# A change to a kernel

A Trainium2 kernel in raw Bass. Each change is traced through the code before it is run; then its result is given, and at the end why.

## The inputs

From the reference program:

~~~python
D_MODEL = 1024
BATCH = 1
SEQ = 1024
DEPTH = 1
GRID_W = 64
EPS = 1e-6
D_MIX = D_MODEL
NA_HEAD_DIM = 64
NA_WIDTH = D_MIX // 2
NA_HEADS = NA_WIDTH // NA_HEAD_DIM
NA_KH = 8
NA_KW = 16
DN_HEAD_DIM = 128
DN_WIDTH = D_MIX - NA_WIDTH
DN_HEADS = DN_WIDTH // DN_HEAD_DIM
DN_CONV = 5
DN_CHUNK = 64
IN_SIZES = (NA_WIDTH,) * 4 + (DN_WIDTH,) * 4 + (DN_HEADS,) * 4
D_IN = sum(IN_SIZES)
MIX_WIDTH = D_MODEL
FNET_WIDTH = MIX_WIDTH // 2
FNET_GROUPS = 4
FNET_GROUP_DIM = FNET_WIDTH // FNET_GROUPS
HEAD_DIM = 64
N_Q_HEADS = (MIX_WIDTH - FNET_WIDTH) // HEAD_DIM
N_KV_HEADS = 2
GQA_GROUP = N_Q_HEADS // N_KV_HEADS
ATTN_WIDTH = N_Q_HEADS * HEAD_DIM
KV_WIDTH = N_KV_HEADS * HEAD_DIM
IN_WIDTH = FNET_WIDTH + ATTN_WIDTH + 2 * KV_WIDTH
D_FF = 2752
AXIS_DIM = HEAD_DIM // 2
ROPE_THETA = 10000.0
Q_BLOCK = 128
_drawn_inputs = setup_inputs
def setup_inputs(seed=0):
    out = dict(first_inputs(seed))
    for name, value in second_inputs(seed + 1).items():
        if name != "x":
            out[name + "_2"] = value
    return out
def setup_inputs(seed=0):
    import zlib
    import numpy as np
    out = dict(_drawn_inputs(seed))
    spreads = {}
    factors = {'norm_w': 4.018,
     'qk_gain_q': 8.0,
     'qk_gain_k': 8.0,
     'rpb': 24.357,
     'dn_norm_w': 6.159,
     'ffn1_norm_2': 2.84,
     'mix_norm_2': 2.731,
     'fnet_b_2': 40.096,
     'q_norm_2': 8.0,
     'k_norm_2': 8.0,
     'ffn2_norm_2': 10.456}
    for name, (base, spread) in spreads.items():
        noise = np.random.default_rng([zlib.crc32(name.encode()), seed]).standard_normal(out[name].shape)
        drawn = base * np.exp(spread * noise) if base else spread * noise
        out[name] = __import__('jax').numpy.asarray(drawn.astype(out[name].dtype))
    for name, factor in factors.items():
        out[name] = (out[name] * factor).astype(out[name].dtype)
    return out
~~~

## The kernel

This version passes the check below. Parts that the changes do not touch are left out, as marked.

~~~python
import itertools
import numpy as np
from contextlib import ExitStack
L = 1024
D = 1024
KC = D // 128
FF = 2752
FT = 22
GROUPS = [4, 4, 4, 4, 3, 3]
EPS = 1e-6
N_INPROJ = 33
NEG = -1.0e30
# ... lines 13 to 17 left out
    at = 0
# ... lines 19 to 28 left out
    def up(self, key):
        self.n[0] += self.step
        if self.counting:
            assert key not in self.value, key
            self.value[key] = self.n[0]
        return self.sem, self.step
# ... lines 35 to 42 left out
class Hand:
    def __init__(self, e):
        self.e, self.seen = e, {}
    def wait_ge(self, sig, key):
        if self.e is None:
            return
        v = sig.value[key]
        if v > self.seen.get(id(sig.n), 0):
            self.e.wait_ge(sig.sem, v)
            self.seen[id(sig.n)] = v
# ... lines 53 to 60 left out
        self.bufs, self.at = bufs, {}
# ... lines 62 to 67 left out
        before, self.until[i], self.at[key] = self.until[i], until, i
# ... lines 69 to 71 left out
def build(nc, A):
    import concourse.bass as bass
    from concourse import mybir
    F = mybir.dt.float32
# ... lines 76 to 79 left out
    MUL, ADD, SUB, MAX = ALU.mult, ALU.add, ALU.subtract, ALU.max
# ... lines 81 to 83 left out
    def sig(name, step=1):
        s = Sig(top.enter_context(nc.semaphore(name)), step)
        sigs.append(s)
        return s
# ... lines 88 to 121 left out
    X = sb(top, [128, KC, L])
    NR, NS, AHEAD = 4, 3, 2
# ... lines 124 to 139 left out
        I_.cv, I_.t1, I_.t2, I_.t3, I_.rf, I_.tk, I_.rs = (sb(st, [128, L]) for _ in range(7))
        I_.nA, I_.rows = sb(st, [64, 1]), sb(st, [64, 128])
    def attention_buffers(st, T, pair_keys):
        T.P = [sb(st, [128, L]) for _ in range(2)]
        T.PT = [(sb(st, [128, pair_keys, 256], R), sb(st, [128, pair_keys, 256], R)) for _ in range(2)]
        T.nmx = [sb(st, [128, 2]) for _ in range(4)]
        T.rec, T.rec2 = sb(st, [128, L]), sb(st, [128, L])
# ... lines 147 to 152 left out
        N_.one, N_.zero = sb(st, [128, 8, 64]), sb(st, [128, 8, 64])
        attention_buffers(st, N_, 6)
    pre.close()
    D_ = Tiles()
    with ExitStack() as st:
        D_.dm = sb(st, [128, 4, 128])
        D_.R, D_.X, D_.Y, D_.D = ([[sb(st, [128, L]) for _ in range(2)] for _ in range(4)] for _ in range(4))
# ... lines 160 to 162 left out
    B_ = Tiles()
    bb = ExitStack()
    B_.raw, B_.sp = weight_buffers(bb)
    B_.acc, B_.sq, B_.rs = (sb(bb, [128, L]) for _ in range(3))
    pair = ExitStack()
    B_.H, B_.Lo = sb(pair, [128, KC, L], R), sb(pair, [128, KC, L], R)
    F1 = Tiles()
    with ExitStack() as st:
        F1.AB = [(sb(st, [128, L], R), sb(st, [128, L], R)) for _ in range(5)]
        F1.sg, F1.ab = sb(st, [128, L]), [sb(st, [128, L]) for _ in range(2)]
# ... lines 173 to 183 left out
    B_.gq = sb(bb, [128, 4, L])
# ... lines 185 to 208 left out
    def mm3(e, out, a, b, start, stop):
        (ah, al), (bh, bl) = a, b
        e.matmul(out, ah, bh, start=start, stop=False)
        e.matmul(out, ah, bl, start=False, stop=False)
        return e.matmul(out, al, bh, start=False, stop=stop)
# ... lines 214 to 216 left out
    def act(e, out, in_, fn, scale=1.0, bias=None):
        if fn in (ACT.Exp, ACT.Ln) and table[0] != "lnexp":
            table[0] = "lnexp"
            e.preload_act_table_set("natural_log_exp_and_others")
        elif fn == ACT.Silu:
            table[0] = "silu"
        if bias is None:
            return e.activation(out, in_, fn, scale=scale)
        return e.activation(out, in_, fn, scale=scale, bias=bias)
# ... lines 226 to 245 left out
    w_hi, w_lo, w_used = sig("w_hi"), sig("w_lo"), sig("w_used")
# ... lines 247 to 251 left out
    def act_weights(e, w, n):
        w.wait_ge(w_load[n % NR], n)
        if n >= NS:
            w.wait_ge(w_used, n - NS)
        T = bufs_of(n)
        act(e, T.sp[n % NS][0][:], T.raw[n % NR][:], ACT.Copy).then_inc(*w_hi.up(n))
    def pool_weights(e, w, n):
        w.wait_ge(w_hi, n)
        T = bufs_of(n)
        hi, lo = T.sp[n % NS]
        e.tensor_tensor(lo[:], T.raw[n % NR][:], hi[:].bitcast(F), SUB).then_inc(*w_lo.up(n))
    def weights_of(n):
        hi, lo = bufs_of(n).sp[n % NS]
        return hi, lo
    def pe_half(e, w, n, out, half, H, Lo, ready, order=tuple(range(KC))):
        hi, lo = weights_of(n)
# ... lines 268 to 294 left out
    def pe_inproj(e, w):
        def factor(buf, before):
# ... lines 297 to 310 left out
        for n in steps_in:
# ... lines 312 to 328 left out
            if n < N_INPROJ:
                pe_half(e, w, n, slot(n % 3), 1, I_.H, I_.Lo, ready).then_inc(*w_used.up(n))
# ... lines 331 to 359 left out
    def dve_inproj(e, w):
        for k in range(KC):
            w.wait_ge(p_hi, k)
            e.scalar_tensor_tensor(I_.Lo[:, k, :], X[:, k, :], NH("norm1", k), I_.H[:, k, :].bitcast(F), MUL,
                                   SUB).then_inc(*p_lo.up(k))
# ... lines 365 to 376 left out
        def factor(out, n, eps):
# ... lines 378 to 406 left out
        def gates_3():
# ... lines 408 to 416 left out
            e.tensor_tensor(ed[:], total, G[:], SUB).then_inc(*p_gd.up("ed"))
        for n in steps_in:
# ... lines 419 to 427 left out
            if 0 <= m < N_INPROJ:
# ... lines 429 to 431 left out
                w.wait_ge(w_used, m)
# ... lines 433 to 440 left out
                e.tensor_tensor(y_of(m), slot(m % 3), I_.rs[:], MUL).then_inc(*p_y.up(m))
# ... lines 442 to 465 left out
    def act_inproj(e, w):
        for n in range(3):
            act_weights(e, w, n)
        for k in range(KC):
            w.wait_ge(x_in[k], k)
            act(e, I_.H[:, k, :], X[:, k, :], ACT.Copy, scale=NH("norm1", k)).then_inc(*p_hi.up(k))
# ... lines 472 to 477 left out
        def factor(out, n, scale, eps):
# ... lines 479 to 498 left out
        for n in steps_in:
# ... lines 500 to 506 left out
            if kind_of(m) == "silu":
                w.wait_ge(p_y, m)
                act(e, y_of(m), y_of(m), ACT.Silu).then_inc(*p_silu.up(m))
            if conved(m):
                w.wait_ge(p_conv, (m, 4))
                act(e, y_of(m), I_.cv[:], ACT.Silu).then_inc(*p_silu.up(m))
# ... lines 513 to 534 left out
            for m, turned in ((n - 2, kind_of(n - 2) in ("v", "dv")), (n - 3, kind_of(n - 3) == "dk")):
                if turned:
# ... lines 537 to 539 left out
                    act(e, I_.tk[:], slot(3), ACT.Copy).then_inc(*p_tk.up(m))
# ... lines 541 to 595 left out
        def __init__(self, i, c, j, t, nk, k0, base, b0=0):
# ... lines 597 to 613 left out
    def pe_attention(e, w, S, operands, aside):
        T, units = S.T, S.units
        n = len(units)
        for i in range(n + 2):
# ... lines 618 to 639 left out
            if i >= 2 and i % 2:
# ... lines 641 to 648 left out
                w.wait_ge(S.lo, (i - 2, u.banks[-1]))
# ... lines 650 to 666 left out
    def act_attention(e, w, S, aside):
        T, units = S.T, S.units
        n = len(units)
        for i in range(n + 7):
# ... lines 671 to 676 left out
            if 1 <= i <= n:
# ... lines 678 to 681 left out
                for c0 in u.banks:
                    w.wait_ge(S.turn, (i - 1, c0))
                    src, hi, lo = turned(u, c0, S.tring[i - 1, c0], *T.PT[two % 2])
                    act(e, hi, src, ACT.Copy).then_inc(*S.hi.up((i - 1, c0)))
# ... lines 686 to 703 left out
    def dve_attention(e, w, S, out, before, aside):
        T, units = S.T, S.units
# ... lines 706 to 711 left out
        for i in range(n + 7):
# ... lines 713 to 735 left out
            if 1 <= i <= n:
                u = units[i - 1]
                for c0 in u.banks:
                    src, hi, lo = turned(u, c0, S.tring[i - 1, c0], *T.PT[(i - 1) // 2 % 2])
                    w.wait_ge(S.hi, (i - 1, c0))
                    e.tensor_tensor(lo, src, hi.bitcast(F), SUB).then_inc(*S.lo.up((i - 1, c0)))
# ... lines 742 to 783 left out
        two = lambda V: V[:].rearrange("p t j (h n) -> p t (j h) n", h=2)[:, :, 0:4:3, :]
# ... lines 785 to 787 left out
    def act_na(e, w):
        def prep(i):
            for c, x in na_prep.get(i, []):
                src, hi, lo = na_places(c, x)
# ... lines 792 to 794 left out
                act(e, hi, src, ACT.Copy).then_inc(*na_hi.up((c, x)))
# ... lines 796 to 803 left out
    def pool_na(e, w):
        for i in range(-1, len(na_units) + 7):
            for c, x in na_prep.get(i, []):
                src, hi, lo = na_places(c, x)
                w.wait_ge(na_hi, (c, x))
                e.tensor_tensor(lo, src, hi.bitcast(F), SUB).then_inc(*na_lo.up((c, x)))
# ... lines 810 to 875 left out
    def pe_delta(e, w):
# ... lines 877 to 931 left out
        def scan(b, r, between):
            for n in range(8):
# ... lines 934 to 960 left out
                for a, h, d in cs:
# ... lines 962 to 967 left out
                    e.matmul(p[:, 128:256], D_.D[h][d][:, c], vn_of(a), start=True, stop=True).then_inc(*s_po.up(key))
# ... lines 969 to 994 left out
    def dve_delta(e, w):
# ... lines 996 to 1002 left out
        def matrices(h):
# ... lines 1004 to 1007 left out
            for d in range(2):
                w.wait_ge(d_qk, h)
                e.tensor_tensor(D_.D[h][d][:], slots_d["qk", h], D_.D[h][d][:], MUL).then_inc(*d_in.up((h, d)))
        def blocks(b):
# ... lines 1012 to 1018 left out
            for j in range(31):
# ... lines 1020 to 1025 left out
                e.tensor_tensor(Wb[:, 0:n, n:32], Wb[:, 0:n, n:32], tmp_b[:, 0:n, 0:k], SUB).then_inc(*i_sub.up((b, j)))
                yield
        def level(b, unit, r):
# ... lines 1029 to 1044 left out
            if what == "XY" or d == 1:
                w.wait_ge(l_x, key)
                e.tensor_tensor(X_[:], X_[:], r[("x",) + key], SUB).then_inc(*l_x1.up(key))
            if what == "XY" or d == 0:
                w.wait_ge(l_y, key)
                e.tensor_tensor(Y_[:], Y_[:], r[("y",) + key], SUB).then_inc(*l_y1.up(key))
# ... lines 1051 to 1084 left out
        def finish(h, part):
            O, var, aux, rs = D_.X[h][0], D_.var[h][:, 0:8], D_.var[h][:, 8:16], D_.var[h][:, 16:24]
# ... lines 1087 to 1089 left out
            elif part == 1:
                w.wait_ge(o_sq, h)
                e.tensor_reduce(var, v8(D_.D[h][0]), AX, ADD).then_inc(*o_var.up(h))
            elif part == 2:
# ... lines 1094 to 1097 left out
                e.scalar_tensor_tensor(rs, aux, -3.0, rs, ADD, MUL).then_inc(*o_f1.up(h))
                w.wait_ge(o_f1, h)
                e.tensor_tensor(v8(O[:]), v8(O[:]), bcl(rs), MUL).then_inc(*o_n.up(h))
# ... lines 1101 to 1130 left out
    def act_delta(e, w):
        def decays(h):
            for d in range(2):
                w.wait_ge(d_diff, (h, d))
                act(e, D_.D[h][d][:], D_.D[h][d][:], ACT.Exp).then_inc(*d_exp.up((h, d)))
        def backward(h):
            w.wait_ge(d_tr, h)
            act(e, D_.R[h][1][:], slots_d["tr", h], ACT.Copy).then_inc(*d_r1.up(h))
        def first_x(b):
            for a in range(4):
                h, d = chain(b, a)
                w.wait_ge(d_xt, (h, d))
                act(e, D_.X[h][d][:], slots_d["xt", h, d], ACT.Copy).then_inc(*d_x0.up((h, d)))
        def level(b, unit):
# ... lines 1145 to 1147 left out
            if what == "P" and l == 1:
                w.wait_ge(l_p, (h, d, 1))
                w.wait_ge(kt_load[h % 3], h)
                for t in range(8):
                    m = act(e, D_.R[h][d][:, tok[t]], X[:, kt_at[h], tok[t]], ACT.Copy, scale=ed[:, t, hd:hd + 1])
                m.then_inc(*d_kd.up((h, d)))
            if what == "F":
                w.wait_ge(*((l_y1, (h, d, 1)) if d == 0 else (l_x1, (h, d, 1))))
                for t in range(8):
                    m = act(e, T_of(h, d)[:, tok[t]], T_of(h, d)[:, tok[t]], ACT.Copy, scale=beta[:, t, hd:hd + 1])
                m.then_inc(*d_tb.up((h, d)))
        def scan(b, r, between):
            for n in range(8):
                between(2 * n)
                for a in range(4):
# ... lines 1163 to 1165 left out
                    act(e, vn_of(a), r[("2",) + key][:, 0:128], ACT.Copy).then_inc(*s_vn.up(key))
                between(2 * n + 1)
                for a in range(4):
                    h, d = chain(b, a)
                    key, t, hd = (h, d, n), n if d == 0 else 7 - n, hd_of(h, d)
                    if n:
                        w.wait_ge(s_po, key)
                        act(e, O_at(h, d)[:, tok[t]], r[("o",) + key][:, 0:128], ACT.Copy,
                            scale=eg[:, t, hd:hd + 1]).then_inc(*s_oa.up(key))
        def finish(h, part):
            aux, rs = D_.var[h][:, 8:16], D_.var[h][:, 16:24]
            if part == 0:
                w.wait_ge(o_add, h)
                act(e, D_.D[h][0][:], D_.X[h][0][:], ACT.Square).then_inc(*o_sq.up(h))
            else:
# ... lines 1181 to 1183 left out
                act(e, rs, aux, ACT.Exp, scale=-0.5).then_inc(*o_rs.up(h))
                w.wait_ge(o_rs, h)
                act(e, aux, rs, ACT.Square, scale=float(np.sqrt(1.0 / 128))).then_inc(*o_rs2.up(h))
# ... lines 1187 to 1205 left out
    def pool_delta(e, w):
        def scaled_decays(h):
            for d in range(2):
                w.wait_ge(d_exp, (h, d))
                w.wait_ge(brow_load[d], h)
                e.tensor_tensor(D_.R[h][d][:], D_.D[h][d][:], brow[d], MUL).then_inc(*d_db.up((h, d)))
        def zeros(h):
            for d in range(2):
                e.memset(D_.Y[h][d][:], 0.0).then_inc(*d_zero.up((h, d)))
        zeros(0)
        scaled_decays(0)
        zeros(1)
        scaled_decays(1)
        scaled_decays(2)
        zeros(2)
        scaled_decays(3)
        zeros(3)
    def sp_delta(e, w):
# ... lines 1224 to 1240 left out
        def gather(b):
            for a in range(4):
                h, d = chain(b, a)
                w.wait_ge(*((d_mt, (h, d)) if d == 0 else (d_r1, h)))
                for i in range(4):
                    k = slice(32 * i, 32 * i + 32)
# ... lines 1247 to 1253 left out
        def blocks_out(b):
# ... lines 1255 to 1257 left out
            for a in range(4):
                h, d = chain(b, a)
                w.wait_ge(d_zero, (h, d))
                for i in range(4):
                    k = slice(32 * i, 32 * i + 32)
# ... lines 1263 to 1286 left out
        for h in range(3):
            kt(h)
        blocks_in(1)
        blocks_out(1)
        kt(3)
        for h in range(4):
            q_again(h)
        z(0)
        z(1)
        w.wait_ge(s_po, (0, 1, 7))
        e.dma_start(X[:, 2, :], na_d[2]).then_inc(*na_back[2].up("back"))
        for h in (2, 3):
            z(h)
        for k in (3, 0, 1):
            e.dma_start(X[:, k, :], na_d[k]).then_inc(*na_back[k].up("back"))
# ... lines 1302 to 1312 stand in the diff
        for s, k in before:
            w.wait_ge(s, k)
        return p
    def pe_factor(e, w, stage):
        p = pe_slot(w, ("sum", stage), [(b_f0, stage)])
        w.wait_ge(b_acc, (stage, KC - 1))
        for h in halves:
            m = e.matmul(p[:, h], ONES, B_.acc[:, h], start=True, stop=True)
        m.then_inc(*b_sum.up(stage))
    def pe_tile(e, w, n, T, ready, until, factor=None, order=tuple(range(KC))):
        p = pe_slot(w, n, until)
        pe_half(e, w, n, p, 0, T.H, T.Lo, ready, order)
        if factor:
            pe_factor(e, w, factor)
        pe_half(e, w, n, p, 1, T.H, T.Lo, ready, order).then_inc(*w_used.up(n))
    def act_factor(e, w, stage, last):
        p = slots["sum", stage]
        w.wait_ge(b_sum, stage)
        act(e, B_.sq[:], p, ACT.Ln, scale=1.0 / D, bias=C("eps")).then_inc(*b_ln.up(stage))
        w.wait_ge(b_ln, stage)
        if last is not None:
            w.wait_ge(b_ev, last)
        act(e, B_.rs[:], B_.sq[:], ACT.Exp, scale=-0.5).then_inc(*b_rs.up(stage))
        w.wait_ge(b_rs, stage)
        act(e, B_.sq[:], B_.rs[:], ACT.Square, scale=float(np.sqrt(1.0 / D))).then_inc(*b_rs2.up(stage))
    def dve_factor(e, w, stage):
        w.wait_ge(b_rs2, stage)
        e.scalar_tensor_tensor(B_.sq[:], slots["sum", stage], EPS * D, B_.sq[:], ADD, MUL).then_inc(*b_f0.up(stage))
        w.wait_ge(b_f0, stage)
        e.scalar_tensor_tensor(B_.rs[:], B_.sq[:], -3.0, B_.rs[:], ADD, MUL).then_inc(*b_f1.up(stage))
        w.wait_ge(b_f1, stage)
    def act_squares(e, w, stage, k, ready):
# ... lines 1345 to 1347 left out
        if k == 0:
            if prev:
                w.wait_ge(b_sum, prev)
            act(e, B_.acc[:], X[:, k, :], ACT.Square).then_inc(*b_sq.up((stage, k)))
        else:
# ... lines 1353 to 1356 left out
            act(e, B_.sq[:], X[:, k, :], ACT.Square).then_inc(*b_sq.up((stage, k)))
    def pool_squares(e, w, stage, k):
        if k:
# ... lines 1360 to 1362 left out
            e.tensor_tensor(B_.acc[:], B_.acc[:], B_.sq[:], ADD).then_inc(*b_acc.up((stage, k)))
    def act_operand(e, w, stage, k, T, ready):
        for s, key in ready:
            w.wait_ge(s, key)
        act(e, T.H[:, k, :], X[:, k, :], ACT.Copy, scale=NH(norm_name[stage], k)).then_inc(*b_hi.up((stage, k)))
    def dve_operand(e, w, stage, k, T):
        w.wait_ge(b_hi, (stage, k))
        e.scalar_tensor_tensor(T.Lo[:, k, :], X[:, k, :], NH(norm_name[stage], k), T.H[:, k, :].bitcast(F), MUL,
                               SUB).then_inc(*b_lo_d.up((stage, k)))
    ready_of = lambda stage: lambda k: [(b_lo_d, (stage, k))]
    b_src = sig("b_src")
    reload_in = x_in
    mix_in = dma("mix", 4)
    class OutProj:
        def __init__(self, name, first, T, order, src, stage):
            self.name, self.first, self.T, self.order, self.src, self.stage = name, first, T, order, src, stage
    OUT1 = OutProj("out1", W_OUT1, B_, (2, 4, 5, 6, 7, 3, 0, 1), lambda k: X[:, k, :], "ffn1")
    OUT2 = OutProj("out2", W_OUT2, B2, (4, 5, 6, 7, 0, 1, 2, 3),
                   lambda k: B2.tmp[k][:] if k < 4 else B_.gq[:, k - 4, :], "ffn2")
    lo_by = lambda k: b_lo_d if k % 2 else b_lo_p
    def pe_outproj(e, w, P):
        ready = lambda k: [(lo_by(k), (P.name, k))]
        for m in range(KC):
            pe_tile(e, w, P.first + m, P.T, ready, [(b_x, (P.name, m))], order=P.order)
    def act_outproj(e, w, P):
        for i, k in enumerate(P.order):
# ... lines 1389 to 1392 left out
            act(e, P.T.H[:, k, :], P.src(k), ACT.Copy).then_inc(*b_hi.up((P.name, k)))
            if P is OUT1 and i == 1:
                act_weights(e, w, P.first)
        if P is OUT1:
            act_weights(e, w, P.first + 1)
        for m in range(KC):
            act_weights(e, w, P.first + m + 2)
# ... lines 1400 to 1402 left out
        for k in range(KC):
            act_operand(e, w, P.stage, k, P.T, [(w_used, P.first + KC - 1)])
    def dve_outproj(e, w, P):
        for k in P.order:
            if k % 2:
                w.wait_ge(b_hi, (P.name, k))
                e.tensor_tensor(P.T.Lo[:, k, :], P.src(k), P.T.H[:, k, :].bitcast(F),
                                SUB).then_inc(*b_lo_d.up((P.name, k)))
        for m in range(KC):
            w.wait_ge(w_used, P.first + m)
            if P is OUT1:
                w.wait_ge(reload_in[m], "again")
            e.tensor_tensor(X[:, m, :], X[:, m, :], slots[P.first + m], ADD).then_inc(*b_x.up((P.name, m)))
        for k in range(KC):
            dve_operand(e, w, P.stage, k, P.T)
    def pool_outproj(e, w, P):
        for i, k in enumerate(P.order):
            if k % 2 == 0:
                w.wait_ge(b_hi, (P.name, k))
                e.tensor_tensor(P.T.Lo[:, k, :], P.src(k), P.T.H[:, k, :].bitcast(F),
                                SUB).then_inc(*b_lo_p.up((P.name, k)))
            if P is OUT1 and i == 1:
                pool_weights(e, w, P.first)
        if P is OUT1:
            pool_weights(e, w, P.first + 1)
        for m in range(KC):
            pool_weights(e, w, P.first + m + 2)
            if m:
                pool_squares(e, w, P.stage, m - 1)
        pool_squares(e, w, P.stage, KC - 1)
    class Ffn:
        def __init__(self, name, first, T, F, stage, after):
            self.name, self.T, self.F, self.stage, self.after = name, T, F, stage, after
            self.plan, self.n_of, self.group_of, self.end_of = [], [], [], []
            self.n, self.i = first, 0
            self.gate_ups(GROUPS[0])
            for g in range(len(GROUPS)):
                if g + 1 < len(GROUPS):
                    self.gate_ups(1)
                self.plan.append(("down", g, self.n))
                self.n += 4
# ... lines 1444 to 1450 stand in the diff
            for _ in range(count):
# ... lines 1452 to 1458 stand in the diff
            return (w_used, n) if o % 2 else (b_dn, (self.name, g, o))
    FFN1 = Ffn("ffn1", W_FFN1, B_, F1, "ffn1", "mixn")
    FFN2 = Ffn("ffn2", W_FFN2, B2, F2, "ffn2", "fin")
    final_group = len(GROUPS) - 1
# ... lines 1463 to 1470 stand in the diff
                    nw = n + o // 2
                    hi, lo = weights_of(nw)
                    p = pe_slot(w, (P.name, i, o), [P.x_ready(i, o)])
# ... lines 1474 to 1483 stand in the diff
        sg = P.F.sg
        for what, i, n in P.plan:
            if what == "gate_up":
                if first:
                    dve_factor(e, w, P.stage)
                    first = False
                ab = P.F.ab[i % 2]
                w.wait_ge(w_used, n)
                if i:
                    w.wait_ge(f_mul, (P.name, i - 1))
# ... lines 1494 to 1504 stand in the diff
                    w.wait_ge(*(P.x_ready(i - 1, o) if i else (b_lo_d, (P.stage, o))))
                    e.scalar_tensor_tensor(X[:, o, :], slots[P.name, i, o], 0.5, X[:, o, :], MUL,
                                           ADD).then_inc(*P.x_ready(i, o)[0].up((P.name, i, o)))
                    if i == final_group and P.after == "mixn":
                        dve_operand(e, w, P.after, o, P.T)
    def act_ffn(e, w, P):
        first = True
        sg = P.F.sg
        for what, i, n in P.plan:
            if what == "gate_up":
                act_next(e, w, n)
# ... lines 1516 to 1528 stand in the diff
                        act_next(e, w, n + o // 2)
                    if i == final_group:
                        act_squares(e, w, P.after, o, [P.x_ready(i, o)])
                        if P.after == "mixn":
                            act_operand(e, w, P.after, o, P.T, [(w_used, P.last_up)])
    def pool_ffn(e, w, P):
# ... lines 1535 to 1540 stand in the diff
                e.tensor_tensor(al[:], P.F.ab[i % 2][:], ah[:].bitcast(F), SUB).then_inc(*f_lo.up((P.name, i)))
            else:
                for o in range(KC):
                    if o % 2 == 0:
                        pool_next(e, w, n + o // 2)
                    if i == final_group:
                        pool_squares(e, w, P.after, o)
    def act_next(e, w, n):
        if n + 2 < NW:
            act_weights(e, w, n + 2)
    def pool_next(e, w, n):
        if n + 2 < NW:
            pool_weights(e, w, n + 2)
    def sp_next(e, w, n):
        if n + 6 < NW:
            sp_weights(e, w, n + 6)
    q2_store, alt_load, yb_store = dma("q2", 3), dma("alt"), dma("yb", 2)
    t_pe, t_y5p, g_pe = kinds("mix_pe", 3)
    m_hi, t_hi, t_alt, t_y5, g_cs, g_hi = kinds("mix_act", 6)
    m_lo, t_lo, g_sub, g_add, g_mid, g_out = kinds("mix_dve", 6)
    g_lo = sig("mix_pool")
    TH, TL = (b[:].rearrange("p t (g n) -> p t g n", g=4) for b in (B_.H, B_.Lo))
    flat_t = lambda T, t: T[:, t, :, :].rearrange("p g n -> p (g n)")
    def pe_mix2(e, w):
        for m in range(10):
            pe_tile(e, w, W_IN2 + m, B_, ready_of("mixn"), [(b_ev, W_IN2 + m)], factor="mixn" if m == 0 else None)
        hi, lo = weights_of(W_DFT)
        w.wait_ge(w_lo, W_DFT)
        for t in range(8):
            p = pe_slot(w, ("t", t), [(t_lo, t)])
            for g in range(4):
                w.wait_ge(m_lo, g)
                m = mm3(e, p[:, 256 * g:256 * g + 256], (M_.UH[:, g, tok[t]], M_.UL[:, g, tok[t]]),
                        (hi[:, 0:256], lo[:, 0:256]), True, True)
            m.then_inc(*(t_pe.up(t) if t < 7 else w_used.up(W_DFT)))
# ... lines 1576 to 1584 left out
        for t in range(8):
            hi, lo = weights_of(W_TAB + t)
            w.wait_ge(w_lo, W_TAB + t)
            for g in range(4):
                for d in range(2):
                    a = slice(128 * d, 128 * d + 128)
                    m = mm3(e, out[g][:, halves[d]], (TH[:, t, g, a], TL[:, t, g, a]),
                            (hi[:, halves[d]], lo[:, halves[d]]), t == 0, t == 7)
            m.then_inc(*w_used.up(W_TAB + t))
        hi, lo = weights_of(W_FNET)
        w.wait_ge(w_lo, W_FNET)
        for g in range(4):
            p = pe_slot(w, ("m", g), [(g_out, g)])
            w.wait_ge(g_lo, g)
            for h in halves:
                m = mm3(e, p[:, h], (hi[:, tok[g]], lo[:, tok[g]]), (M_.UH[:, g, h], M_.UL[:, g, h]), True, True)
            m.then_inc(*(g_pe.up(g) if g < 3 else w_used.up(W_FNET)))
    t_done = lambda t: (t_pe, t) if t < 7 else (w_used, W_DFT)
    g_done = lambda g: (g_pe, g) if g < 3 else (w_used, W_FNET)
    def act_mix2(e, w):
        for m in range(10):
            act_next(e, w, W_IN2 + m)
            if m == 0:
                act_factor(e, w, "mixn", FFN1.last_up)
            if m < 4:
                w.wait_ge(b_ev, W_IN2 + m)
                act(e, M_.UH[:, m, :], M_.tmp[m % 3][:], ACT.Copy).then_inc(*m_hi.up(m))
        phase_end(e, w, "act", "mix2a", q2_store, who=("act", "dve", "pool"), also=[(w_used, W_DFT - 1)])
        act_next(e, w, W_DFT)
        for t in range(8):
            w.wait_ge(*t_done(t))
            act(e, flat_t(TH, t), slots["t", t], ACT.Copy).then_inc(*t_hi.up(t))
        w.wait_ge(alt_load, 0)
        act(e, M_.alt[:], M_.y5[:, 0:2], ACT.Copy).then_inc(*t_alt.up(0))
        w.wait_ge(t_y5p, 0)
        act(e, M_.y5[:], slots["y5"][:, 0:8], ACT.Copy, scale=float(1.0 / np.sqrt(L * 128.0))).then_inc(*t_y5.up(0))
        for t in range(8):
            act_next(e, w, W_TAB + t)
        act_next(e, w, W_FNET)
        for g in range(4):
            if g == 0:
                w.wait_ge(w_used, W_TAB + 7)
            else:
                w.wait_ge(g_add, g - 1)
            act(e, M_.cs[g % 2][:], slots["f", g][:, 0:512], ACT.Copy).then_inc(*g_cs.up(g))
            for s in (g_sub, g_add, g_mid):
                w.wait_ge(s, g)
            act(e, M_.UH[:, g, :], M_.yb[g % 2][:], ACT.Copy).then_inc(*g_hi.up(g))
    def dve_mix2(e, w):
        for m in range(10):
            if m == 0:
                dve_factor(e, w, "mixn")
            w.wait_ge(w_used, W_IN2 + m)
            if m >= 3:
                w.wait_ge(*((m_lo, m - 3) if m < 7 else (q2_store[m % 3], m - 3)))
            e.tensor_tensor(M_.tmp[m % 3][:], slots[W_IN2 + m], B_.rs[:], MUL).then_inc(*b_ev.up(W_IN2 + m))
            if m < 4:
                w.wait_ge(m_hi, m)
                e.tensor_tensor(M_.UL[:, m, :], M_.tmp[m % 3][:], M_.UH[:, m, :].bitcast(F),
                                SUB).then_inc(*m_lo.up(m))
        phase_end(e, w, "dve", "mix2a", q2_store, who=("act", "dve", "pool"), also=[(w_used, W_DFT - 1)])
        for t in range(8):
            w.wait_ge(t_hi, t)
            e.tensor_tensor(flat_t(TL, t), slots["t", t], flat_t(TH, t).bitcast(F), SUB).then_inc(*t_lo.up(t))
        for g in range(4):
            y, p = M_.yb[g % 2], slots["f", g]
# ... lines 1651 to 1653 left out
            e.tensor_tensor(y[:, 0:512], M_.cs[g % 2][:], p[:, 512:1024], SUB).then_inc(*g_sub.up(g))
# ... lines 1655 to 1657 left out
        for g in range(4):
# ... lines 1659 to 1661 left out
            ts(e, y[:], slots["m", g], C("fb", g), None, ADD).then_inc(*g_out.up(g))
    def pool_mix2(e, w):
        for m in range(10):
            pool_next(e, w, W_IN2 + m)
        phase_end(e, w, "pool", "mix2a", q2_store, who=("act", "dve", "pool"), also=[(w_used, W_DFT - 1)])
        for n in range(W_DFT, W_FNET + 1):
            pool_next(e, w, n)
        for g in range(4):
            w.wait_ge(g_hi, g)
            e.tensor_tensor(M_.UL[:, g, :], M_.yb[g % 2][:], M_.UH[:, g, :].bitcast(F), SUB).then_inc(*g_lo.up(g))
    def sp_mix2(e, w):
        for m in range(10):
            sp_next(e, w, W_IN2 + m)
            if m >= 4:
                w.wait_ge(b_ev, W_IN2 + m)
                e.dma_start(pj[m - 4], M_.tmp[m % 3][:]).then_inc(*q2_store[m % 3].up(m))
        phase_end(e, w, None, "mix2a", q2_store, who=("act", "dve", "pool"), also=[(w_used, W_DFT - 1)])
# ... lines 1679 to 1691 left out
    class Normed:
        def __init__(self, c):
            self.c = c
            self.sq, self.var, self.n = Q_.big0 if c == "k" else Q_.big
            self.raw, self.load = {"k": (Q_.first[0], (first_load[0], 0)), 0: (Q_.first[2], (first_load[2], 2))}.get(
                c, (Q_.raw, (raw_load, c)))
            self.hi, self.lo = Q_.KV if c == "k" else Q_.Q[c % 2]
# ... lines 1699 to 1704 left out
        p, before = GQ.sring.take(key, until)
# ... lines 1706 to 1723 left out
    def act_norm(e, w, N, step):
# ... lines 1725 to 1741 left out
        elif step == 10:
# ... lines 1743 to 1745 left out
            act(e, N.hi[:], N.n[:], ACT.Copy).then_inc(*q_hi.up(c))
# ... lines 1747 to 1773 left out
    def pool_norm(e, w, N, step):
# ... lines 1775 to 1779 left out
        elif step == 10:
            w.wait_ge(q_hi, c)
            e.tensor_tensor(N.lo[:], N.n[:], N.hi[:].bitcast(F), SUB).then_inc(*q_lo.up(c))
    def first_norms(e, w, norm, values):
        two = [Normed("k"), Normed(0)]
# ... lines 1785 to 1816 left out
        one, zero = (b[:, 0:512].rearrange("p (a n) -> p a n", a=8) for b in Q_.big[0:2])
# ... lines 1818 to 1824 left out
    def dve_gqa(e, w):
        def values():
            w.wait_ge(v_hi, 0)
            p = GQ.sring["v"].rearrange("p (t f) -> p t f", t=8)
            for j in range(2):
                m = e.tensor_tensor(Q_.V[1][:, :, j, v_cols[j]], p[:, :, v_cols[j]],
                                    Q_.V[0][:, :, j, v_cols[j]].bitcast(F), SUB)
# ... lines 1832 to 1836 left out
        dve_attention(e, w, GQ, lambda u: B_.gq[:, u.c, :], None, norms_between(e, w, dve_norm))
# ... lines 1838 to 1843 left out
    def sp_gqa(e, w):
        for n in range(3):
            e.dma_start(Q_.first[n][:], pj[n]).then_inc(*first_load[n].up(n))
# ... lines 1847 to 1853 left out
    f_out = sig("f_out")
    def pe_final(e, w):
        pe_factor(e, w, "fin")
    def act_final(e, w):
        act_factor(e, w, "fin", FFN2.last_up)
    def dve_final(e, w):
        dve_factor(e, w, "fin")
        for k in range(KC):
# ... lines 1862 to 1864 left out
            e.scalar_tensor_tensor(B2.fo[k % 4][:], X[:, k, :], NH("fin", k), B_.rs[:], MUL,
# ... lines 1866 to 1873 left out
    ffn_end = lambda P: dict(who=("act", "dve", "pool"), also=[(w_used, P.n - 1)])
# ... lines 1875 to 1891 left out
    def act_all(e, w):
# ... lines 1893 to 1907 left out
        phase_end(e, w, "act", "out2", who=("act", "dve", "pool"), also=[(w_used, W_FFN2 - 1)])
# ... lines 1909 to 1911 left out
    def dve_all(e, w):
# ... lines 1913 to 1929 left out
        phase_end(e, w, "dve", "out2", who=("act", "dve", "pool"), also=[(w_used, W_FFN2 - 1)])
# ... lines 1931 to 1933 left out
    def pool_all(e, w):
# ... lines 1935 to 1948 left out
        phase_end(e, w, "pool", "out2", who=("act", "dve", "pool"), also=[(w_used, W_FFN2 - 1)])
        pool_ffn(e, w, FFN2)
        phase_end(e, w, "pool", "ffn2", **ffn_end(FFN2))
    def sp_all(e, w):
# ... lines 1953 to 1959 left out
        for n in range(N_INPROJ, N_INPROJ + NR):
            sp_weights(e, w, n)
        for i, k in enumerate(OUT1.order):
            w.wait_ge(lo_by(k), (OUT1.name, k))
            e.dma_start(X[:, k, :], A["xT"][k]).then_inc(*reload_in[k].up("again"))
            if i in (2, 4):
                sp_weights(e, w, N_INPROJ + NR + i // 2 - 1)
        for n in range(N_INPROJ, W_IN2):
# ... lines 1968 to 2004 left out
def _tiles(w, pad_to=None):
    K, M = w.shape
    return np.ascontiguousarray(w.reshape(K // 128, 128, M // 128, 128).transpose(2, 1, 0, 3)).reshape(M // 128, 128, K)
def _layout(inputs):
    f = np.float32
    I = {k: np.asarray(v) for k, v in inputs.items()}
    cols, ncst = const_columns()
    cst = np.zeros((128, ncst), f)
    def put(name, a):
        at, n = cols[name]
        cst[:, at:at + n] = a
    for name, src in (("norm1", I["norm_w"][0]), ("ffn1", I["ffn1_norm_2"]), ("mixn", I["mix_norm_2"]),
                      ("ffn2", I["ffn2_norm_2"]), ("fin", I["final_norm_2"])):
        put(name, src.reshape(8, 128).T)
    two = lambda a: np.concatenate([a, a])[:, None]
# ... lines 2020 to 2023 left out
    put("conv", I["conv_w"][0].reshape(5, 12, 128).transpose(2, 1, 0).reshape(128, 60))
    cst[32:40, cols["alog"][0]] = I["a_log"][0].reshape(8)
    cst[32:40, cols["dtb"][0]] = I["dt_bias"][0].reshape(8)
# ... lines 2027 to 2030 left out
    put("eps128", 128 * EPS)
    put("one", 1.0)
    put("ident", np.eye(128, dtype=f))
    put("ones", 1.0)
    blk = np.arange(128) // 64
    same = blk[:, None] == blk[None, :]
    put("bones", same.astype(f))
    i = np.arange(128)
    put("tri", np.concatenate([i[:, None] <= i[None, :], i[:, None] >= i[None, :]], 1).astype(f))
    w_in = I["w_in"][0]
    gates = np.zeros((D, 128), f)
    g16 = w_in[:, 4096:4112]
    gates[:, 0:4], gates[:, 4:8] = g16[:, 0:4], g16[:, 8:12]
    gates[:, 32:36], gates[:, 36:40] = g16[:, 4:8], g16[:, 12:16]
    parts = [_tiles(np.concatenate([w_in[:, :4096], gates], 1))[IN_ORDER], _tiles(I["w_out"][0])]
# ... lines 2046 to 2059 stand in the diff
                gu(1)
            for mp in range(4):
                t = np.zeros((1, 128, 1024), f)
                t[0, :, :nk * 256] = dp[at:at + nk, :, mp, :].transpose(1, 0, 2).reshape(128, nk * 256)
                out.append((t, "d"))
            at += nk
            if g_ + 1 < len(GROUPS):
                gu(GROUPS[g_ + 1] - 1)
        return [o[0] for o in out]
    parts += ffn(I["ffn1_w_gate_2"], I["ffn1_w_up_2"], I["ffn1_w_down_2"])
    w2 = I["w_in_2"]
    wf, wq, wk, wv = w2[:, :512], w2[:, 512:1024], w2[:, 1024:1152], w2[:, 1152:1280]
    heads = np.array([[c, c + 4] for c in range(4)]).reshape(-1)
    wq = wq.reshape(D, 8, 64)[:, heads].reshape(D, 512)
    parts += [_tiles(wf), _tiles(wk), _tiles(wv), _tiles(wq)]
    n = np.arange(128)
    ang = 2 * np.pi * ((n[:, None] * n[None, :]) % 128) / 128
    x1 = np.zeros((1, 128, 1024), f)
# ... lines 2078 to 2081 left out
    tab = np.concatenate([np.cos(ang) * sc, np.sin(ang) * sc], 1).astype(f).reshape(8, 128, 1024)
    x2 = np.zeros((1, 128, 1024), f)
    x2[0, :, 0:512] = I["fnet_w_2"].transpose(1, 0, 2).reshape(128, 512)
    wo2 = I["w_out_2"]
    wo2 = np.concatenate([wo2[:512], wo2[512:].reshape(8, 64, D)[heads].reshape(512, D)], 0)
    parts += [x1, tab, x2, _tiles(wo2)]
    parts += ffn(I["ffn2_w_gate_2"], I["ffn2_w_up_2"], I["ffn2_w_down_2"])
    wts = np.concatenate(parts, 0)
    rpb = I["rpb"][0]
    c, kc = np.arange(64), np.arange(64)
    lo = np.clip(c - 8, 0, 48)
    ok = (kc[None, :] >= lo[:, None]) & (kc[None, :] < lo[:, None] + 16)
# ... lines 2094 to 2096 left out
    for half in range(2):
        r = slice(64 * half, 64 * half + 64)
# ... lines 2099 to 2105 left out
    dm = np.zeros((128, 4, 128), f)
# ... lines 2107 to 2114 left out
    ang = np.concatenate([ar, ar, ac, ac] * 2, 0)
    rope = np.stack([np.cos(ang), np.sin(ang)], 1).astype(f)
    rp = np.zeros((128, 128), f)
# ... lines 2118 to 2122 left out
    alt = np.zeros((128, 2), f)
    alt[:] = (1.0 - 2.0 * (i % 2))[:, None]
    return dict(xT=np.ascontiguousarray(I["x"][0].T).reshape(8, 128, L), cst=cst, wts=wts,
                rpb=tabs.reshape(8, 128, 23 * 64), dmask=dm, rope=rope, rperm=rp, alt=alt)
def kernel(**inputs):
# ... lines 2128 to 2139 left out
    return np.ascontiguousarray(np.asarray(r.results[0]["out_0_dram"]).reshape(D, L).T).reshape(1, L, D)
~~~

## The check

Each version is built for the chip and then run in the instruction-level simulator with its race detector on. The run must end, and the outputs must be finite and agree with the reference within bounds. A version can fail by a data race, a semaphore race, a deadlock, NaN or inf, wrong values, a read of memory that it has not written, or a refusal by the build. The simulator fills memory that was never written with NaN and refuses most reads of bytes that still belong to an earlier tile. The race detector takes semaphore waits and drains, with what follows from them, as order. Queue order serves between TensorE's matmuls and transposes, except in the row-tile case below; on another engine it does not order a compute instruction's write after an earlier compute instruction's read, whatever the distance. It also counts as data races, when nothing orders them, two engines on one PSUM bank and 32-partition quadrant, reads included; two matmuls from different row tiles of one tiling mode into one bank and quadrant; and two Pool instructions in which different Q7 cores both read or both write the same 16 partitions, the cores being counted from each operand's start partition. A wait on an engine's compute instruction covers its earlier compute instructions. Most reads of SBUF or PSUM bytes last written under another tensor's name are refused, padding included.

## Change 1, to the kernel above

~~~diff
--- before.py
+++ after.py
@@ -1302,11 +1302,11 @@
     b_hi, b_lo_d, b_lo_p = sig("b_hi"), sig("b_lo_d"), sig("b_lo_p")
     b_x, b_sq, b_acc, b_sum = sig("b_x"), sig("b_sq"), sig("b_acc"), sig("b_sum")
     b_ln, b_rs, b_rs2, b_f0, b_f1, b_ev, b_dn = (sig("b_" + n) for n in ("ln", "rs", "rs2", "f0", "f1", "ev", "dn"))
-    f_silu, f_mul, f_hi, f_lo = (sig("f_" + n) for n in ("silu", "mul", "hi", "lo"))
+    f_silu, f_mul, f_hi, f_lo, f_lo_half = (sig("f_" + n) for n in ("silu", "mul", "hi", "lo", "lo_half"))
     slots = ring([slot(i) for i in range(4)])
     norm_name = {"ffn1": "ffn1", "mixn": "mixn", "ffn2": "ffn2", "fin": "fin"}
     stage_before = {"ffn1": None, "mixn": "ffn1", "ffn2": "mixn", "fin": "ffn2"}
-    W_OUT1, W_FFN1, W_IN2 = N_INPROJ, N_INPROJ + 8, N_INPROJ + 76
+    W_OUT1, W_FFN1, W_IN2 = N_INPROJ, N_INPROJ + 8, N_INPROJ + 75
     W_DFT, W_TAB, W_FNET, W_OUT2, W_FFN2 = W_IN2 + 10, W_IN2 + 11, W_IN2 + 19, W_IN2 + 20, W_IN2 + 28
     def pe_slot(w, key, until):
         p, before = slots.take(key, until)
@@ -1444,7 +1444,7 @@
                 self.end_of.append(self.n - 1)
                 if g + 1 < len(GROUPS):
                     self.gate_ups(GROUPS[g + 1] - 1)
-            self.last_up = self.n_of[-1] + 1
+            self.last_up = self.n_of[-1]
             self.group_of = [g for g, k in enumerate(GROUPS) for _ in range(k)]
             self.first_of = [sum(GROUPS[:g]) for g in range(len(GROUPS))]
         def gate_ups(self, count):
@@ -1452,7 +1452,7 @@
                 self.plan.append(("gate_up", self.i, self.n))
                 self.n_of.append(self.n)
                 self.i += 1
-                self.n += 2
+                self.n += 2 if self.i < FT else 1
         def x_ready(self, g, o):
             return (b_x, (self.name, g, o))
         def down_done(self, g, o, n):
@@ -1463,8 +1463,10 @@
     def pe_ffn(e, w, P):
         for what, i, n in P.plan:
             if what == "gate_up":
-                pe_tile(e, w, n, P.T, ready_of(P.stage), [(b_ev, n)], factor=P.stage if i == 0 else None)
-                pe_tile(e, w, n + 1, P.T, ready_of(P.stage), [(b_ev, n + 1)])
+                done = [(b_ev, n if i < FT - 1 else (n, "up"))]
+                pe_tile(e, w, n, P.T, ready_of(P.stage), done, factor=P.stage if i == 0 else None)
+                if i < FT - 1:
+                    pe_tile(e, w, n + 1, P.T, ready_of(P.stage), [(b_ev, n + 1)])
             else:
                 first, nk = P.first_of[i], GROUPS[i]
                 for o in range(KC):
@@ -1474,10 +1476,14 @@
                     w.wait_ge(w_lo, nw)
                     for h in halves:
                         for k in range(nk):
-                            w.wait_ge(f_lo, (P.name, first + k))
+                            w.wait_ge(*((f_lo, (P.name, first + k)) if first + k < FT - 1 else (f_lo_half, P.name)))
                             ah, al = P.F.AB[(first + k) % 5]
                             a = slice((2 * k + o % 2) * 128, (2 * k + o % 2) * 128 + 128)
-                            m = mm3(e, p[:, h], (hi[:, a], lo[:, a]), (ah[:, h], al[:, h]), k == 0, k == nk - 1)
+                            if first + k < FT - 1:
+                                m = mm3(e, p[:, h], (hi[:, a], lo[:, a]), (ah[:, h], al[:, h]), k == 0, k == nk - 1)
+                            else:
+                                e.matmul(p[:, h], hi[:, a], ah[:, h], start=k == 0, stop=False)
+                                m = e.matmul(p[:, h], lo[0:64, a], ah[0:64, h], start=False, stop=True)
                     m.then_inc(*(w_used.up(nw) if o % 2 else b_dn.up((P.name, i, o))))
     def dve_ffn(e, w, P):
         first = True
@@ -1494,11 +1500,20 @@
                 e.tensor_tensor(sg[:], slots[n], B_.rs[:], MUL).then_inc(*b_ev.up(n))
                 if i >= 2:
                     w.wait_ge(f_lo, (P.name, i - 2))
-                w.wait_ge(w_used, n + 1)
-                e.tensor_tensor(ab[:], slots[n + 1], B_.rs[:], MUL).then_inc(*b_ev.up(n + 1))
+                if i < FT - 1:
+                    r, up = slice(0, 128), n + 1
+                    w.wait_ge(w_used, n + 1)
+                    e.tensor_tensor(ab[:], slots[n + 1], B_.rs[:], MUL).then_inc(*b_ev.up(up))
+                else:
+                    r, up = slice(0, 64), (n, "up")
+                    e.tensor_tensor(ab[r, :], slots[n][64:128, :], B_.rs[r, :], MUL).then_inc(*b_ev.up(up))
                 w.wait_ge(f_silu, (P.name, i))
-                w.wait_ge(b_ev, n + 1)
-                e.tensor_tensor(ab[:], ab[:], sg[:], MUL).then_inc(*f_mul.up((P.name, i)))
+                w.wait_ge(b_ev, up)
+                e.tensor_tensor(ab[r, :], ab[r, :], sg[r, :], MUL).then_inc(*f_mul.up((P.name, i)))
+                if i == FT - 1:
+                    w.wait_ge(f_hi, (P.name, i))
+                    ah = P.F.AB[i % 5][0]
+                    e.tensor_tensor(ah[64:128, :], ab[r, :], ah[r, :].bitcast(F), SUB).then_inc(*f_lo_half.up(P.name))
             else:
                 for o in range(KC):
                     w.wait_ge(*P.down_done(i, o, n + o // 2))
@@ -1516,13 +1531,15 @@
                 if first:
                     act_factor(e, w, P.stage, None if P is FFN1 else W_DFT - 1)
                     first = False
-                act_next(e, w, n + 1)
+                if i < FT - 1:
+                    act_next(e, w, n + 1)
+                r = slice(0, 128 if i < FT - 1 else 64)
                 w.wait_ge(b_ev, n)
-                act(e, sg[:], sg[:], ACT.Silu).then_inc(*f_silu.up((P.name, i)))
+                act(e, sg[r, :], sg[r, :], ACT.Silu).then_inc(*f_silu.up((P.name, i)))
                 w.wait_ge(f_mul, (P.name, i))
                 if i >= 5:
                     w.wait_ge(w_used, P.end_of[P.group_of[i - 5]])
-                act(e, P.F.AB[i % 5][0][:], P.F.ab[i % 2][:], ACT.Copy).then_inc(*f_hi.up((P.name, i)))
+                act(e, P.F.AB[i % 5][0][r, :], P.F.ab[i % 2][r, :], ACT.Copy).then_inc(*f_hi.up((P.name, i)))
             else:
                 for o in range(KC):
                     if o % 2 == 0:
@@ -1535,6 +1552,8 @@
         for what, i, n in P.plan:
             if what == "gate_up":
                 pool_next(e, w, n)
+                if i == FT - 1:
+                    continue
                 pool_next(e, w, n + 1)
                 w.wait_ge(f_hi, (P.name, i))
                 ah, al = P.F.AB[i % 5]
@@ -2046,14 +2065,18 @@
     def ffn(g, u, d):
         pad = lambda a: np.concatenate([a, np.zeros((D, FT * 128 - FF), f)], 1)
         tg, tu = _tiles(pad(g)), _tiles(pad(u))
-        dp = np.concatenate([d, np.zeros((FT * 128 - FF, D), f)], 0).reshape(FT, 128, 4, 256)
+        dp = np.concatenate([d, d[FT * 128 - 128:]], 0).reshape(FT, 128, 4, 256)
+        both = _tiles(np.concatenate([g[:, FT * 128 - 128:], u[:, FT * 128 - 128:]], 1))
         out = []
         at = 0
         def gu(n):
             for _ in range(n):
                 i = sum(1 for o in out if o[1] == "g")
-                out.append((tg[i:i + 1], "g"))
-                out.append((tu[i:i + 1], "u"))
+                if i < FT - 1:
+                    out.append((tg[i:i + 1], "g"))
+                    out.append((tu[i:i + 1], "u"))
+                else:
+                    out.append((both, "g"))
         gu(GROUPS[0])
         for g_, nk in enumerate(GROUPS):
             if g_ + 1 < len(GROUPS):
~~~

### Trace

1. The hunks, in order:
   - A new semaphore `f_lo_half`; `W_IN2` drops from +76 to +75.
   - `last_up` becomes `n_of[-1]`; the last gate_up takes one weight tile.
   - `pe_ffn`: gate_up 21 is one tile, its slot held until `(b_ev, (n, "up"))`. The last down chunk waits on `f_lo_half` and uses two matmuls, the second with K=64.
   - `dve_ffn`: for i=21, up comes from PSUM partitions 64:128 into `ab[0:64]`. The product uses rows 0:64, and a residual goes to `ah[64:128]`.
   - `act_ffn`: rows 0:64 for i=21, one `act_next`.
   - `pool_ffn`: one `pool_next`, then `continue`.
   - `_layout`: a joint gate/up tile, and the last 64 down rows repeated.

2. Weight counts. FF = 2752, and 22*128-128 = 2688, so 64 columns remain. `both` is [1024, 128], one tile. Each FFN has 21*2+1+24 = 67 tiles, and 8+67 = 75 matches `W_IN2`. In `gate_ups`, i=20 makes `self.i` 21 and adds 2; i=21 makes it 22 and adds 1. The host's `gu` gives two tiles for i<21 and `both` for i=21, so the order agrees. The definition of `NW` and the loads on SP are left out; nothing printed contradicts the new count.

3. Does every weight get split exactly once? With n the joint tile, gate_up 20 has tiles n-2 and n-1, and splits n and n+1 on both ACT and Pool. Gate_up 21 calls next(n), splitting n+2. Down 5 starts at n+1, and its o=0 trip splits n+3. Nothing is skipped or split twice. Pool's `continue` stands after `pool_next(e, w, n)`, so the split remains.

4. Arithmetic. `dp` has 2752+64 = 2816 rows, and the last tile is the real 64 rows twice. `ah` holds the high part in 0:64 and the residual in 64:128. `e.matmul(p[:, h], hi[:, a], ah[:, h], ...)` gives hi·ah + hi·al, and `lo[0:64, a]` with `ah[0:64, h]` adds lo·ah. These are the three products of `mm3`. The group has nk=3, so k=2 has start False (k=0 started it) and stop comes on the final matmul. For k=0, 1 the ordinary path runs.

5. Are all bytes of `ah` = AB[21%5=1][0] written? ACT writes rows 0:64 (`f_hi`) and DVE rows 64:128 (`f_lo_half`). PE waits on `f_lo_half`; DVE incremented it after waiting on `f_hi` of 21, so both halves are ordered. AB[1][1] is not read for this tile.

6. Can DVE overwrite `ah` while PE reads tile 16 from it? ACT waits on `w_used` of `end_of[group_of[16]]`, which is group 4, before writing. DVE's wait on `f_hi` 21 carries that order to rows 64:128. Down 4 precedes gate_up 20 in the plan, so that wait is satisfiable.

7. `ab[1]` at i=21: the last users are tile 19's ACT copy and Pool subtract. `w.wait_ge(f_lo, (P.name, i - 2))` waits on Pool, which itself waited on `f_hi` 19. The up multiply then writes rows 0:64, `b_ev` (n,"up") is awaited before the in-place product, and the residual's read of `ab` follows `f_hi`, which followed `f_mul`. Each DVE read-after-write has a semaphore.

8. `sg`: DVE writes all rows after `f_mul` 20. ACT applies Silu to 0:64 after `b_ev` n; DVE multiplies after `f_silu`. Rows 64:128 hold scaled up values that nobody reads.

9. PSUM. PE's slot is read twice by DVE, for all partitions and then for 64:128. The holder releases at `(n, "up")`, the second read. DVE starts after `w_used` n, which half 1 increments. No other engine meets DVE on that bank.

10. Is `B_.rs` rewritten too early? `act_factor(e, w, "mixn", FFN1.last_up)` waits only on `b_ev` n, while the up multiply reads `rs` later. However, ACT has already waited on `f_mul` 21, which DVE issued after waiting on `(n, "up")`. That covers the read. H and Lo reuse goes through `(w_used, P.last_up)`, now the joint tile and still the last reader.

11. Missing keys or cycles? `f_lo` of 21 is never raised. The printed waits on `f_lo` reach i-2 = 19 in DVE, and in PE only `first + k < FT - 1`. DVE's new wait on `f_hi` 21 needs ACT, which needs `f_mul` 21, already issued, and down 4, already past. ACT's `act_next` needs the use of an earlier weight, which PE reaches without this tile's residual. No cycle appears. `f_lo_half` and `b_ev` are raised by DVE alone, with distinct keys per FFN, so no increments compete.

12. Operand legality. The up multiply has one PSUM input at partition 64 and one SBUF input at 0; the Trainium skill's Vector page limits two SBUF inputs with different start quadrants, and one PSUM tensor input is allowed. The residual has both SBUF inputs at quadrant 0 and its output at 64; that page treats the output's quadrant separately, merely as a cause of holding. Output `ah` keeps the type R that the other residuals use.

13. Does the K=64 matmul race with K=128 matmuls in the same bank? It uses rows 0:64, starting at 0, and the full one covers all rows. The check's rule names different row tiles of one tiling mode; here the modes differ, and no second 64-row tile at row 64 is issued. The tensor engine page of the Trainium skill has matmuls start and end in program order. The PSUM bits add onto the same columns and quadrants.

14. Ring shift. One fewer tile moves `slots` and the n%3, n%4 positions after FFN1. Waits are looked up by key (`slots.take`, `w_used` n-NS), and `M_.tmp` goes by m, so the shift carries through. The mix slots between are partly left out.

15. Weighing. No printed line produces a fault. The riskiest new access is DVE's write of `ah[64:128]`, closed by `w.wait_ge(f_hi, (P.name, i))` before it and PE's `f_lo_half` wait after it. The residual risk is the unseen `NW` and the cross-partition and K=64 forms at build. The forecast is a pass.

Verdict before the run: it passes the check (chance of passing: 83 in 100).

### Result

The version passed the check. It also gave the right result on a Trainium2 chip.

## Why change 1 passed

A near version failed with a data race:

~~~text
RaceCondition: Serialization hazard (Pool instruction with Q7 core 4 writing SBUF partitions 64-79 then Pool instruction with Q7 core 0 writing SBUF partitions 64-79): the earlier instruction is Pool instruction #178 and engine Pool is only synchronized with Pool instructions through #175 when the current instruction issues; two Q7 cores both reading, or both writing, the same 16 SBUF partitions at the same time can corrupt data and hang the Pool engine (seen on trn2 hardware). Make the Pool engine wait for the earlier instruction's completion before it issues the current one.
Earlier instruction:
[cut]
~~~

From that version to this one (the hunks that bear on the fault; one other is left out):

~~~diff
--- before.py
+++ after.py
@@ -1477,5 +1477,5 @@
                     for h in halves:
                         for k in range(nk):
-                            w.wait_ge(f_lo, (P.name, first + k))
+                            w.wait_ge(*((f_lo, (P.name, first + k)) if first + k < FT - 1 else (f_lo_half, P.name)))
                             ah, al = P.F.AB[(first + k) % 5]
                             a = slice((2 * k + o % 2) * 128, (2 * k + o % 2) * 128 + 128)
@@ -1511,4 +1511,8 @@
                 w.wait_ge(b_ev, up)
                 e.tensor_tensor(ab[r, :], ab[r, :], sg[r, :], MUL).then_inc(*f_mul.up((P.name, i)))
+                if i == FT - 1:
+                    w.wait_ge(f_hi, (P.name, i))
+                    ah = P.F.AB[i % 5][0]
+                    e.tensor_tensor(ah[64:128, :], ab[r, :], ah[r, :].bitcast(F), SUB).then_inc(*f_lo_half.up(P.name))
             else:
                 for o in range(KC):
@@ -1549,13 +1553,10 @@
             if what == "gate_up":
                 pool_next(e, w, n)
-                if i < FT - 1:
-                    pool_next(e, w, n + 1)
+                if i == FT - 1:
+                    continue
+                pool_next(e, w, n + 1)
                 w.wait_ge(f_hi, (P.name, i))
                 ah, al = P.F.AB[i % 5]
-                if i < FT - 1:
-                    e.tensor_tensor(al[:], P.F.ab[i % 2][:], ah[:].bitcast(F), SUB).then_inc(*f_lo.up((P.name, i)))
-                else:
-                    e.tensor_tensor(ah[64:128, :], P.F.ab[i % 2][0:64, :], ah[0:64, :].bitcast(F),
-                                    SUB).then_inc(*f_lo.up((P.name, i)))
+                e.tensor_tensor(al[:], P.F.ab[i % 2][:], ah[:].bitcast(F), SUB).then_inc(*f_lo.up((P.name, i)))
             else:
                 for o in range(KC):
~~~

The easiest place to break is the residual of the last tile, the only elementwise result of that tile whose output starts at partition 64: `ah[64:128, :]` from rows 0:64. In this version it stands in `dve_ffn`. `w.wait_ge(f_hi, (P.name, i))` puts it after ACT's write of `ah[r, :]`, and through ACT's `end_of` wait after PE's last use of that buffer. PE then waits on `(f_lo_half, P.name)` before reading all 128 rows.

The near version issued the same subtract on Pool. The deciding rule comes from the message and the check's text: Q7 cores are counted from each operand's start partition, and two unordered Pool instructions may not have different cores write the same 16 partitions. The output starts at 64, so core 0 writes 64-79, where core 4 writes in a full 128-row instruction. Pool #178, which the printed message does not identify, is likely the `lo[:]` split from `pool_next(e, w, n)` just before. Pool was ordered only through #175. The wait on `f_hi` does not complete that split.

Here `if i == FT - 1:` with `continue` keeps the shifted write off Pool. The Pool subtracts printed in `pool_ffn` and `pool_weights` use whole tiles, so each core keeps its partitions.

The trace in hindsight. The forecast was right. Steps 5 and 6 decided it: the `f_hi` wait on DVE and the `f_lo_half` wait on PE order the write of `ah[64:128]`.

Step 10 says `act_factor` "waits only on `b_ev` n"; the code also has `w.wait_ge(b_sum, stage)` and a wait on `b_ln`. Its conclusion through `f_mul` 21 holds.

The counts recompute: 67 tiles per FFN, 75 in all, 2816 rows, AB index 1.

The trace did not ask what the shifted output would do on Pool, the risk the near run exposed. Steps 2 and 14 leaned on the left-out `NW` and SP loads; the pass settles them, along with the K=64 matmul of step 13 and the cross-partition forms of step 12.

To carry over. When a Pool instruction's operand starts at another partition than its neighbours' operands, count its Q7 cores from that start and look for a wait on the earlier Pool instructions whose other cores write the same 16 partitions. If the work moves to another engine instead, check that its producer and consumer waits move with it.
